# A change to a kernel

A Trainium2 kernel in Tile. Each change is traced through the code before it is run; then its result is given, and at the end why.

## The reference

~~~python
import numpy as np
def setup_inputs():
    batch, m, k, n = 16, 512, 512, 512
    return {
        "x": np.random.randn(batch, m, k).astype(np.float32),
        "weight": np.random.randn(k, n).astype(np.float32),
        "scale": np.float32(0.125),
        "mask": (np.triu(np.ones((m, n))) == 0).astype(np.float32),
    }
def reference(x: np.ndarray, weight: np.ndarray, scale: float,
              mask: np.ndarray) -> np.ndarray:
    y = scale * np.matmul(x, weight)
    y = np.where(mask == 1, y, -1e9)
    y_max = np.max(y, axis=-1, keepdims=True)
    y_exp = np.exp(y - y_max)
    return (y_exp / np.sum(y_exp, axis=-1, keepdims=True)).astype(np.float32)
import numpy as _np_drawn
_drawn = setup_inputs
def setup_inputs():
    _np_drawn.random.seed(199779177)
    return _drawn()
~~~

## The kernel

This version passes the check below.

~~~python
from contextlib import ExitStack
import concourse.bass as bass
import concourse.tile as tile
from concourse import bass_utils, mybir
from concourse._compat import with_exitstack
FP32 = mybir.dt.float32
BF16 = mybir.dt.bfloat16
AF = mybir.ActivationFunctionType
ALU = mybir.AluOpType
MASK_NEG = -512.0
P = 128
BUFS = 8
WARM = 12
LINE = 128
@with_exitstack
def kernel_body(
    ctx: ExitStack,
    tc: tile.TileContext,
    x: bass.AP,
    weight: bass.AP,
    scale: float,
    mask: bass.AP,
    out: bass.AP,
):
    nc = tc.nc
    B, M, K = x.shape
    K2, N = weight.shape
    assert K == K2 and N == 512 and K == 512 and M == 512 and B % 4 == 0
    KT = K // P
    T = 4
    E = 4
    Q = M // P
    U = B
    PASSES = U // BUFS
    x_r = x.rearrange("(c e) (q p t) k -> c q p e (t k)", e=E, q=Q, t=T)
    out_r = out.rearrange("(c e) (q p t) n -> c q p e (t n)", e=E, q=Q, t=T)
    section = ctx.enter_context(ExitStack())
    section.enter_context(tc.tile_critical(no_gpsimd_drain=True))
    def sbuf(name, shape, dtype):
        return ctx.enter_context(nc.sbuf_tensor(name, shape, dtype))[:]
    def psum(name, shape, dtype):
        return ctx.enter_context(nc.psum_tensor(name, shape, dtype))[:]
    s_end = nc.alloc_semaphore("s_end")
    sems = []
    def sem(name, *dims):
        if dims:
            return [sem(f"{name}{i}", *dims[1:]) for i in range(dims[0])]
        sems.append(nc.alloc_semaphore(name))
        return sems[-1]
    ident_bf = sbuf("ident_bf", [P, P], BF16)
    w_f32 = sbuf("w_f32", [P, KT, N], FP32)
    w_bf = sbuf("w_bf", [P, KT, N], BF16)
    diag_f32 = sbuf("diag_f32", [P, Q, P], FP32)
    diag_bf = sbuf("diag_bf", [P, Q, P], BF16)
    spread = sbuf("spread", [P, T, P], BF16)
    zeros = sbuf("zeros", [P, N], BF16)
    ots = [sbuf(f"ot{i}", [P, T, N], FP32) for i in range(BUFS)]
    xfs = [sbuf(f"xf{i}", [P, T, K], FP32) for i in range(BUFS)]
    xb = sbuf("xb", [P, T, K], BF16)
    xts = [sbuf(f"xt{i}", [P, KT, T, P], BF16) for i in range(2)]
    rsums = [sbuf(f"rsum{i}", [P, T], FP32) for i in range(BUFS)]
    rinvs = [sbuf(f"rinv{i}", [P, T], FP32) for i in range(BUFS)]
    pts = [psum(f"pt{i}", [P, 2, T, P], BF16) for i in range(2)]
    pys = [psum(f"py{t}", [P, N], FP32) for t in range(T)]
    idle = psum("idle", [P, N], FP32)
    s_issued = sem("s_issued")
    s_x = sem("s_x", BUFS)
    s_o = sem("s_o", BUFS)
    s_mask = sem("s_mask", Q)
    s_w, s_wbf, s_zero, s_fill = sem("s_w"), sem("s_wbf"), sem("s_zero"), sem("s_fill")
    s_ident, s_spread, s_diag, s_pool = sem("s_ident"), sem("s_spread"), sem("s_diag"), sem("s_pool")
    s_cast = sem("s_cast", Q)
    s_pta, s_ptb = sem("s_pta", Q), sem("s_ptb", Q)
    s_eva, s_evv = sem("s_eva", Q), sem("s_evv", Q)
    s_py = sem("s_py", Q, T)
    s_exp = sem("s_exp", Q, T)
    s_inv, s_mul = sem("s_inv", BUFS), sem("s_mul", BUFS)
    s_norm = sem("s_norm")
    def quarter(u):
        return Q - 1 - u % Q
    def load(u):
        b = u % BUFS
        nc.sync.dma_start(xfs[b].rearrange("p t k -> p (t k)"), x_r[u // Q, quarter(u)]).then_inc(s_x[b], 16)
    def load_mask(q):
        r = slice(q * P, (q + 1) * P)
        nc.sync.dma_start(diag_f32[:, q], mask[r, r]).then_inc(s_mask[q], 16)
    load(0)
    nc.sync.dma_start(w_f32, weight.rearrange("(p kt) n -> p kt n", kt=KT)).then_inc(s_w, 16)
    load_mask(3)
    load(1)
    load(2)
    load(3)
    load_mask(2)
    load(4)
    load_mask(1)
    load(5)
    load_mask(0)
    load(6)
    load(7)
    nc.sync.wait_ge(s_fill, 1)
    for u in range(U):
        b = u % BUFS
        nc.sync.wait_ge(s_norm, u + 1)
        nc.sync.dma_start(out_r[u // Q, quarter(u)], ots[b].rearrange("p t n -> p (t n)")).then_inc(
            s_o[b] if u + BUFS < U else s_end, 16
        )
        if u + BUFS < U:
            load(u + BUFS)
    nc.sync.sem_inc(s_issued, 1)
    steps = 0
    def pool_step(ins):
        nonlocal steps
        ins.then_inc(s_pool, 1)
        steps += 1
        nc.gpsimd.wait_ge(s_pool, steps)
    def fill(b):
        NC = (quarter(b) + 1) * P
        if NC < N:
            pool_step(nc.gpsimd.memset(ots[b][:, :, NC:], 0.0))
        if NC == P:
            pool_step(nc.gpsimd.memset(ots[b][0:E, 0, NC:], 1.0 / N))
    pool_step(nc.gpsimd.memset(ident_bf, 0.0))
    nc.gpsimd.affine_select(
        out=ident_bf,
        in_=ident_bf,
        compare_op=ALU.not_equal,
        fill=1.0,
        base=0,
        pattern=[[-1, P]],
        channel_multiplier=1,
    ).then_inc(s_ident, 1)
    for s in (s_eva[Q - 1], s_evv[Q - 1], *s_exp[Q - 2], *s_exp[Q - 1]):
        nc.gpsimd.sem_inc(s, 1)
    for s in s_o:
        nc.gpsimd.sem_inc(s, 16)
    for b in range(BUFS // 2):
        fill(b)
    for j in range(Q):
        q = quarter(j)
        nc.gpsimd.wait_ge(s_mask[q], 16)
        pool_step(
            nc.gpsimd.tensor_scalar(
                out=diag_bf[:, q],
                in0=diag_f32[:, q],
                scalar1=-MASK_NEG,
                scalar2=MASK_NEG,
                op0=ALU.mult,
                op1=ALU.add,
            )
        )
        nc.gpsimd.sem_inc(s_diag, 1)
        if j == 0:
            for b in range(BUFS // 2, BUFS):
                fill(b)
            nc.gpsimd.sem_inc(s_fill, 1)
    nc.gpsimd.wait_ge(s_issued, 1)
    nums = sorted(s.num for s in sems)
    assert nums == list(range(nums[0], nums[0] + len(nums)))
    nc.gpsimd.sem_clear(range(nums[0], nums[0] + len(nums)))
    vector = nc.vector
    def cast(u, k, m):
        vector.wait_ge(s_x[u % BUFS], m * 16)
        vector.tensor_copy(xb, xfs[u % BUFS]).then_inc(s_cast[u % Q], 1)
    def evict_v(u, k):
        vector.wait_ge(s_ptb[u % Q], k)
        vector.tensor_copy(xts[u % 2][:, 2:4], pts[1]).then_inc(s_evv[u % Q], 1)
    def normalise(u, k, m):
        b, j = u % BUFS, u % Q
        NC = (quarter(u) + 1) * P
        ot = ots[b][:, :, :NC]
        vector.wait_ge(s_exp[j][T - 1], k + 1 if j >= Q - 2 else k)
        vector.reciprocal(rinvs[b], rsums[b]).then_inc(s_inv[b], 1)
        vector.wait_ge(s_inv[b], m)
        mul = vector.tensor_tensor(
            out=ot, in0=ot, in1=rinvs[b].unsqueeze(2).to_broadcast([P, T, NC]), op=ALU.mult
        )
        if NC == P:
            mul.then_inc(s_mul[b], 1)
            vector.wait_ge(s_mul[b], m)
            vector.memset(ots[b][0:E, 0, :NC], 1.0 / N).then_inc(s_norm, 1)
        else:
            mul.then_inc(s_norm, 1)
    vector.addr_align(LINE, max_nops=0)
    vector.memset(zeros, 0.0).then_inc(s_zero, 1)
    cast(0, 1, 1)
    evict_v(0, 1)
    vector.wait_ge(s_w, 16)
    vector.tensor_copy(w_bf[:, 0:2], w_f32[:, 0:2]).then_inc(s_wbf, 1)
    cast(1, 1, 1)
    evict_v(1, 1)
    cast(2, 1, 1)
    with vector.Fori(1, PASSES + 1) as m:
        ks = [m * 2 + (i - 1) for i in range(3)]
        ks.append(None)
        for j in range(BUFS):
            def ahead():
                evict_v(j + 2, ks[(j + 2) // Q])
                if j + 3 < BUFS:
                    cast(j + 3, None, m)
            def far():
                if j + 2 >= BUFS:
                    evict_v(j + 2, ks[(j + 2) // Q])
                cast(j + 3, None, m + 1)
            if j + 2 < BUFS:
                ahead()
            if j + 3 >= BUFS:
                with vector.If(m < PASSES):
                    far()
            normalise(j, ks[j // Q], m)
    scalar = nc.scalar
    def evict_s(u, k):
        scalar.wait_ge(s_pta[u % Q], k)
        scalar.copy(xts[u % 2][:, 0:2], pts[0]).then_inc(s_eva[u % Q], 1)
    scalar.addr_align(LINE, max_nops=0)
    scalar.wait_ge(s_ident, 1)
    scalar.copy(
        spread.rearrange("k t (p e) -> k t p e", e=E),
        ident_bf.rearrange("k (p t) -> k t p", t=T).unsqueeze(3).to_broadcast([P, T, P // T, E]),
    ).then_inc(s_spread, 1)
    evict_s(0, 1)
    scalar.wait_ge(s_w, 16)
    scalar.copy(w_bf[:, 2:4], w_f32[:, 2:4]).then_inc(s_wbf, 1)
    with scalar.Fori(1, PASSES + 1) as m:
        ks = [m * 2 + (i - 1) for i in range(3)]
        for j in range(BUFS):
            if j + 1 < BUFS:
                evict_s(j + 1, ks[(j + 1) // Q])
            else:
                with scalar.If(m < PASSES):
                    evict_s(j + 1, ks[(j + 1) // Q])
            NC = (quarter(j) + 1) * P
            scalar.wait_ge(s_o[j], m * 16)
            for t in range(T):
                scalar.wait_ge(s_py[j % Q][t], ks[j // Q])
                scalar.activation(
                    out=ots[j][:, t, :NC],
                    in_=pys[t][:, :NC],
                    func=AF.Exp,
                    bias=0.0,
                    scale=float(scale),
                    accum_out=rsums[j][:, t : t + 1],
                ).then_inc(s_exp[j % Q][t], 1)
    tensor = nc.tensor
    def transpose(j, k):
        tensor.wait_ge(s_cast[j], k)
        tensor.wait_ge(s_eva[j - 1], k)
        tensor.wait_ge(s_evv[j - 1], k)
        for kt in range(KT):
            for t in range(T):
                last = tensor.transpose(
                    pts[kt // 2][:, kt % 2, t],
                    xb[:, t].rearrange("p (k kt) -> p kt k", kt=KT)[:, kt],
                    ident_bf,
                )
            if kt % 2:
                last.then_inc((s_pta, s_ptb)[kt // 2][j], 1)
    def multiply(j, k):
        q = quarter(j)
        NC = (q + 1) * P
        tensor.wait_ge(s_diag, j + 1)
        for t in range(T):
            tensor.wait_ge(s_exp[j - 1][t], k)
            for kt in range(KT):
                tensor.matmul(
                    pys[t][:, :NC],
                    lhsT=xts[j % 2][:, kt, t],
                    rhs=w_bf[:, kt, :NC],
                    start=(kt == 0),
                    stop=(kt == KT - 1),
                )
            tensor.matmul(
                pys[t][:, q * P : NC],
                lhsT=spread[:, t],
                rhs=diag_bf[:, q],
                start=False,
                stop=True,
                skip_group_check=True,
            ).then_inc(s_py[j][t], 1)
    def spin(n):
        with tensor.Fori(0, n // 4):
            for _ in range(4):
                tensor.matmul(idle, lhsT=zeros[:, :P], rhs=zeros, start=True, stop=True)
    with tensor.Fori(0, U // Q + 2) as k:
        with tensor.If(k > 0):
            with tensor.If(k < 2):
                tensor.wait_ge(s_zero, 1)
                spin(WARM)
                tensor.wait_ge(s_ident, 1)
            with tensor.If(k < U // Q + 1):
                transpose(0, k)
            with tensor.If(k > 1):
                tensor.wait_ge(s_eva[Q - 1], k)
                tensor.wait_ge(s_evv[Q - 1], k)
                multiply(Q - 1, k)
            with tensor.If(k < 2):
                spin(8)
                tensor.wait_ge(s_spread, 1)
                tensor.wait_ge(s_wbf, 2)
            with tensor.If(k < U // Q + 1):
                for j in range(1, Q):
                    transpose(j, k)
                    multiply(j - 1, k)
    section.close()
    with tc.tile_critical(no_gpsimd_drain=True):
        nc.sync.wait_ge(s_end, 16 * BUFS)
        nc.sync.sem_clear(s_end)
    nc.release_semaphore(s_end)
    for s in sems:
        nc.release_semaphore(s)
_INS = ['x', 'weight', 'scale', 'mask']
_OUTS = [((16, 512, 512), 'float32')]
_NUMBERS = {'scale': 0.125}
def kernel(**inputs):
    import numpy as _np
    import concourse.bacc as _bacc
    import concourse.tile as _tile
    from concourse import mybir as _mybir
    from concourse.bass_utils import run_bass_kernel_spmd as _run
    nc = _bacc.Bacc("TRN2", target_bir_lowering=False, num_devices=1)
    arrays, args = {}, []
    for name in _INS:
        if name in _NUMBERS:
            args.append(_NUMBERS[name])
            continue
        a = _np.ascontiguousarray(inputs[name])
        if a.dtype.kind in "iu":
            a = a.astype(_np.int64)
        arrays[f"in_{name}_dram"] = a
        args.append(nc.dram_tensor(f"in_{name}_dram", a.shape, _mybir.dt.from_np(a.dtype), kind="ExternalInput").ap())
    for i, (shape, dtype) in enumerate(_OUTS):
        dt = _mybir.dt.from_np(_np.dtype(dtype))
        args.append(nc.dram_tensor(f"out_{i}_dram", shape, dt, kind="ExternalOutput").ap())
    with _tile.TileContext(nc) as tc:
        kernel_body(tc, *args)
    r = _run(nc, [arrays], core_ids=[0])
    got = tuple(r.results[0][f"out_{i}_dram"] for i in range(len(_OUTS)))
    return got[0]
~~~

## The check

Each version is built for the chip and then run in the instruction-level simulator with its race detector on. The run must end, and the outputs must be finite and agree with the reference within bounds. A version can fail by a data race, a semaphore race, a deadlock, NaN or inf, wrong values, a read of memory that it has not written, or a refusal by the build. The simulator fills memory that was never written with NaN and refuses most reads of bytes that still belong to an earlier tile. Tile gives a tile its slot at its first write; tiles of one tag take their slots in the order in which the code first writes them, while other ready work may be reordered; a deadlock over slots is found when the kernel is built.

## Change 1, to the kernel above

~~~diff
--- before.py
+++ after.py
@@ -9,7 +9,8 @@
 ALU = mybir.AluOpType
 MASK_NEG = -512.0
 P = 128
-BUFS = 8
+X_BUFS = 11
+OUT_BUFS = 8
 WARM = 12
 LINE = 128
 @with_exitstack
@@ -31,7 +32,6 @@
     E = 4
     Q = M // P
     U = B
-    PASSES = U // BUFS
     x_r = x.rearrange("(c e) (q p t) k -> c q p e (t k)", e=E, q=Q, t=T)
     out_r = out.rearrange("(c e) (q p t) n -> c q p e (t n)", e=E, q=Q, t=T)
     section = ctx.enter_context(ExitStack())
@@ -54,18 +54,18 @@
     diag_bf = sbuf("diag_bf", [P, Q, P], BF16)
     spread = sbuf("spread", [P, T, P], BF16)
     zeros = sbuf("zeros", [P, N], BF16)
-    ots = [sbuf(f"ot{i}", [P, T, N], FP32) for i in range(BUFS)]
-    xfs = [sbuf(f"xf{i}", [P, T, K], FP32) for i in range(BUFS)]
+    ots = [sbuf(f"ot{i}", [P, T, N], FP32) for i in range(OUT_BUFS)]
+    xfs = [sbuf(f"xf{i}", [P, T, K], FP32) for i in range(X_BUFS)]
     xb = sbuf("xb", [P, T, K], BF16)
     xts = [sbuf(f"xt{i}", [P, KT, T, P], BF16) for i in range(2)]
-    rsums = [sbuf(f"rsum{i}", [P, T], FP32) for i in range(BUFS)]
-    rinvs = [sbuf(f"rinv{i}", [P, T], FP32) for i in range(BUFS)]
+    rsums = [sbuf(f"rsum{i}", [P, T], FP32) for i in range(OUT_BUFS)]
+    rinvs = [sbuf(f"rinv{i}", [P, T], FP32) for i in range(OUT_BUFS)]
     pts = [psum(f"pt{i}", [P, 2, T, P], BF16) for i in range(2)]
     pys = [psum(f"py{t}", [P, N], FP32) for t in range(T)]
     idle = psum("idle", [P, N], FP32)
     s_issued = sem("s_issued")
-    s_x = sem("s_x", BUFS)
-    s_o = sem("s_o", BUFS)
+    s_x = sem("s_x", X_BUFS)
+    s_o = sem("s_o", OUT_BUFS)
     s_mask = sem("s_mask", Q)
     s_w, s_wbf, s_zero, s_fill = sem("s_w"), sem("s_wbf"), sem("s_zero"), sem("s_fill")
     s_ident, s_spread, s_diag, s_pool = sem("s_ident"), sem("s_spread"), sem("s_diag"), sem("s_pool")
@@ -74,38 +74,37 @@
     s_eva, s_evv = sem("s_eva", Q), sem("s_evv", Q)
     s_py = sem("s_py", Q, T)
     s_exp = sem("s_exp", Q, T)
-    s_inv, s_mul = sem("s_inv", BUFS), sem("s_mul", BUFS)
-    s_norm = sem("s_norm")
+    s_own, s_norm = sem("s_own"), sem("s_norm")
     def quarter(u):
         return Q - 1 - u % Q
+    def nth(u):
+        return u // Q + 1
+    def right(b):
+        return ots[b][:, :, (quarter(b) + 1) * P :]
     def load(u):
-        b = u % BUFS
+        b = u % X_BUFS
         nc.sync.dma_start(xfs[b].rearrange("p t k -> p (t k)"), x_r[u // Q, quarter(u)]).then_inc(s_x[b], 16)
     def load_mask(q):
         r = slice(q * P, (q + 1) * P)
         nc.sync.dma_start(diag_f32[:, q], mask[r, r]).then_inc(s_mask[q], 16)
     load(0)
+    load(1)
     nc.sync.dma_start(w_f32, weight.rearrange("(p kt) n -> p kt n", kt=KT)).then_inc(s_w, 16)
     load_mask(3)
-    load(1)
     load(2)
-    load(3)
-    load_mask(2)
-    load(4)
-    load_mask(1)
-    load(5)
-    load_mask(0)
-    load(6)
-    load(7)
-    nc.sync.wait_ge(s_fill, 1)
+    for u in range(3, X_BUFS):
+        load(u)
+        if u < Q + 2:
+            load_mask(Q + 1 - u)
+    nc.sync.wait_ge(s_fill, 3)
     for u in range(U):
-        b = u % BUFS
+        b = u % OUT_BUFS
         nc.sync.wait_ge(s_norm, u + 1)
         nc.sync.dma_start(out_r[u // Q, quarter(u)], ots[b].rearrange("p t n -> p (t n)")).then_inc(
-            s_o[b] if u + BUFS < U else s_end, 16
+            s_o[b] if u + OUT_BUFS < U else s_end, 16
         )
-        if u + BUFS < U:
-            load(u + BUFS)
+        if u + X_BUFS < U:
+            load(u + X_BUFS)
     nc.sync.sem_inc(s_issued, 1)
     steps = 0
     def pool_step(ins):
@@ -113,12 +112,6 @@
         ins.then_inc(s_pool, 1)
         steps += 1
         nc.gpsimd.wait_ge(s_pool, steps)
-    def fill(b):
-        NC = (quarter(b) + 1) * P
-        if NC < N:
-            pool_step(nc.gpsimd.memset(ots[b][:, :, NC:], 0.0))
-        if NC == P:
-            pool_step(nc.gpsimd.memset(ots[b][0:E, 0, NC:], 1.0 / N))
     pool_step(nc.gpsimd.memset(ident_bf, 0.0))
     nc.gpsimd.affine_select(
         out=ident_bf,
@@ -131,115 +124,106 @@
     ).then_inc(s_ident, 1)
     for s in (s_eva[Q - 1], s_evv[Q - 1], *s_exp[Q - 2], *s_exp[Q - 1]):
         nc.gpsimd.sem_inc(s, 1)
-    for s in s_o:
-        nc.gpsimd.sem_inc(s, 16)
-    for b in range(BUFS // 2):
-        fill(b)
+    for b in range(1, Q):
+        pool_step(nc.gpsimd.memset(right(b), 0.0))
+    nc.gpsimd.sem_inc(s_fill, 1)
+    nc.gpsimd.wait_ge(s_fill, 2)
+    for b in range(Q - 1, OUT_BUFS, Q):
+        pool_step(nc.gpsimd.memset(right(b)[0:E, 0], 1.0 / N))
+    nc.gpsimd.sem_inc(s_fill, 1)
     for j in range(Q):
         q = quarter(j)
         nc.gpsimd.wait_ge(s_mask[q], 16)
-        pool_step(
-            nc.gpsimd.tensor_scalar(
-                out=diag_bf[:, q],
-                in0=diag_f32[:, q],
-                scalar1=-MASK_NEG,
-                scalar2=MASK_NEG,
-                op0=ALU.mult,
-                op1=ALU.add,
-            )
-        )
-        nc.gpsimd.sem_inc(s_diag, 1)
-        if j == 0:
-            for b in range(BUFS // 2, BUFS):
-                fill(b)
-            nc.gpsimd.sem_inc(s_fill, 1)
+        nc.gpsimd.tensor_scalar(
+            out=diag_bf[:, q],
+            in0=diag_f32[:, q],
+            scalar1=-MASK_NEG,
+            scalar2=MASK_NEG,
+            op0=ALU.mult,
+            op1=ALU.add,
+        ).then_inc(s_diag, 1)
     nc.gpsimd.wait_ge(s_issued, 1)
     nums = sorted(s.num for s in sems)
     assert nums == list(range(nums[0], nums[0] + len(nums)))
     nc.gpsimd.sem_clear(range(nums[0], nums[0] + len(nums)))
     vector = nc.vector
-    def cast(u, k, m):
-        vector.wait_ge(s_x[u % BUFS], m * 16)
-        vector.tensor_copy(xb, xfs[u % BUFS]).then_inc(s_cast[u % Q], 1)
-    def evict_v(u, k):
-        vector.wait_ge(s_ptb[u % Q], k)
+    def cast(u):
+        b = u % X_BUFS
+        vector.wait_ge(s_x[b], 16 * (u // X_BUFS + 1))
+        vector.tensor_copy(xb, xfs[b]).then_inc(s_cast[u % Q], 1)
+    def evict_v(u):
+        vector.wait_ge(s_ptb[u % Q], nth(u))
         vector.tensor_copy(xts[u % 2][:, 2:4], pts[1]).then_inc(s_evv[u % Q], 1)
-    def normalise(u, k, m):
-        b, j = u % BUFS, u % Q
+    def normalise(u):
+        b, j = u % OUT_BUFS, u % Q
         NC = (quarter(u) + 1) * P
         ot = ots[b][:, :, :NC]
-        vector.wait_ge(s_exp[j][T - 1], k + 1 if j >= Q - 2 else k)
-        vector.reciprocal(rinvs[b], rsums[b]).then_inc(s_inv[b], 1)
-        vector.wait_ge(s_inv[b], m)
+        vector.wait_ge(s_exp[j][T - 1], nth(u) + (j >= Q - 2))
+        vector.reciprocal(rinvs[b], rsums[b]).then_inc(s_own, 1)
+        vector.wait_ge(s_own, 2 * u + 1)
         mul = vector.tensor_tensor(
             out=ot, in0=ot, in1=rinvs[b].unsqueeze(2).to_broadcast([P, T, NC]), op=ALU.mult
         )
         if NC == P:
-            mul.then_inc(s_mul[b], 1)
-            vector.wait_ge(s_mul[b], m)
+            mul.then_inc(s_own, 1)
+            vector.wait_ge(s_own, 2 * u + 2)
             vector.memset(ots[b][0:E, 0, :NC], 1.0 / N).then_inc(s_norm, 1)
         else:
             mul.then_inc(s_norm, 1)
+            vector.sem_inc(s_own, 1)
     vector.addr_align(LINE, max_nops=0)
-    vector.memset(zeros, 0.0).then_inc(s_zero, 1)
-    cast(0, 1, 1)
-    evict_v(0, 1)
-    vector.wait_ge(s_w, 16)
-    vector.tensor_copy(w_bf[:, 0:2], w_f32[:, 0:2]).then_inc(s_wbf, 1)
-    cast(1, 1, 1)
-    evict_v(1, 1)
-    cast(2, 1, 1)
-    with vector.Fori(1, PASSES + 1) as m:
-        ks = [m * 2 + (i - 1) for i in range(3)]
-        ks.append(None)
-        for j in range(BUFS):
-            def ahead():
-                evict_v(j + 2, ks[(j + 2) // Q])
-                if j + 3 < BUFS:
-                    cast(j + 3, None, m)
-            def far():
-                if j + 2 >= BUFS:
-                    evict_v(j + 2, ks[(j + 2) // Q])
-                cast(j + 3, None, m + 1)
-            if j + 2 < BUFS:
-                ahead()
-            if j + 3 >= BUFS:
-                with vector.If(m < PASSES):
-                    far()
-            normalise(j, ks[j // Q], m)
+    with vector.Fori(0, 2) as n, vector.If(n > 0):
+        vector.memset(zeros, 0.0).then_inc(s_zero, 1)
+        cast(0)
+        evict_v(0)
+        cast(1)
+        evict_v(1)
+        vector.wait_ge(s_w, 16)
+        vector.tensor_copy(w_bf[:, 0:2], w_f32[:, 0:2]).then_inc(s_wbf, 1)
+        cast(2)
+        for u in range(U):
+            if u + 2 < U:
+                evict_v(u + 2)
+            if u + 3 < U:
+                cast(u + 3)
+            normalise(u)
     scalar = nc.scalar
-    def evict_s(u, k):
-        scalar.wait_ge(s_pta[u % Q], k)
+    def evict_s(u):
+        scalar.wait_ge(s_pta[u % Q], nth(u))
         scalar.copy(xts[u % 2][:, 0:2], pts[0]).then_inc(s_eva[u % Q], 1)
     scalar.addr_align(LINE, max_nops=0)
-    scalar.wait_ge(s_ident, 1)
-    scalar.copy(
-        spread.rearrange("k t (p e) -> k t p e", e=E),
-        ident_bf.rearrange("k (p t) -> k t p", t=T).unsqueeze(3).to_broadcast([P, T, P // T, E]),
-    ).then_inc(s_spread, 1)
-    evict_s(0, 1)
-    scalar.wait_ge(s_w, 16)
-    scalar.copy(w_bf[:, 2:4], w_f32[:, 2:4]).then_inc(s_wbf, 1)
-    with scalar.Fori(1, PASSES + 1) as m:
-        ks = [m * 2 + (i - 1) for i in range(3)]
-        for j in range(BUFS):
-            if j + 1 < BUFS:
-                evict_s(j + 1, ks[(j + 1) // Q])
-            else:
-                with scalar.If(m < PASSES):
-                    evict_s(j + 1, ks[(j + 1) // Q])
-            NC = (quarter(j) + 1) * P
-            scalar.wait_ge(s_o[j], m * 16)
+    with scalar.Fori(0, 2) as n, scalar.If(n > 0):
+        scalar.wait_ge(s_ident, 1)
+        scalar.copy(
+            spread.rearrange("k t (p e) -> k t p e", e=E),
+            ident_bf.rearrange("k (p t) -> k t p", t=T).unsqueeze(3).to_broadcast([P, T, P // T, E]),
+        ).then_inc(s_spread, 1)
+        scalar.wait_ge(s_zero, 1)
+        for b in range(Q + 1, OUT_BUFS):
+            NF = N - (quarter(b) + 1) * P
+            fill = scalar.copy(right(b), zeros[:, :NF].unsqueeze(1).to_broadcast([P, T, NF]))
+        fill.then_inc(s_fill, 1)
+        evict_s(0)
+        evict_s(1)
+        scalar.wait_ge(s_w, 16)
+        scalar.copy(w_bf[:, 2:4], w_f32[:, 2:4]).then_inc(s_wbf, 1)
+        for u in range(U):
+            b, j = u % OUT_BUFS, u % Q
+            NC = (quarter(u) + 1) * P
+            if 0 < u < U - 1:
+                evict_s(u + 1)
+            if u >= OUT_BUFS:
+                scalar.wait_ge(s_o[b], 16 * (u // OUT_BUFS))
             for t in range(T):
-                scalar.wait_ge(s_py[j % Q][t], ks[j // Q])
+                scalar.wait_ge(s_py[j][t], nth(u))
                 scalar.activation(
-                    out=ots[j][:, t, :NC],
+                    out=ots[b][:, t, :NC],
                     in_=pys[t][:, :NC],
                     func=AF.Exp,
                     bias=0.0,
                     scale=float(scale),
-                    accum_out=rsums[j][:, t : t + 1],
-                ).then_inc(s_exp[j % Q][t], 1)
+                    accum_out=rsums[b][:, t : t + 1],
+                ).then_inc(s_exp[j][t], 1)
     tensor = nc.tensor
     def transpose(j, k):
         tensor.wait_ge(s_cast[j], k)
@@ -294,15 +278,18 @@
                 multiply(Q - 1, k)
             with tensor.If(k < 2):
                 spin(8)
-                tensor.wait_ge(s_spread, 1)
-                tensor.wait_ge(s_wbf, 2)
             with tensor.If(k < U // Q + 1):
                 for j in range(1, Q):
                     transpose(j, k)
+                    if j == 1:
+                        with tensor.If(k < 2):
+                            spin(4)
+                            tensor.wait_ge(s_spread, 1)
+                            tensor.wait_ge(s_wbf, 2)
                     multiply(j - 1, k)
     section.close()
     with tc.tile_critical(no_gpsimd_drain=True):
-        nc.sync.wait_ge(s_end, 16 * BUFS)
+        nc.sync.wait_ge(s_end, 16 * OUT_BUFS)
         nc.sync.sem_clear(s_end)
     nc.release_semaphore(s_end)
     for s in sems:
~~~

### Trace

1. The diff, hunk by hunk.
- Constants: `BUFS = 8` becomes `X_BUFS = 11` and `OUT_BUFS = 8`; `PASSES` goes.
- Buffers: `xfs` and `s_x` have 11 entries; `ots`, `rsums`, `rinvs` and `s_o` keep 8.
- `s_inv` and `s_mul` give way to a single `s_own`. Helpers `nth` and `right` are new.
- Sync queue: loads reordered, 11 up front, `wait_ge(s_fill, 3)`, reload `load(u + X_BUFS)`.
- Pool: `fill` goes, the initial `s_o` increments go, memsets are split with ACT through `s_fill`, and `s_diag` sits on the `tensor_scalar`.
- Vector and scalar: unrolled over u, inside `Fori(0, 2)` with `If(n > 0)`.
- Scalar: fills `right(5..7)` from `zeros`, and does `evict_s(1)` early.
- Tensor: the `s_spread` and `s_wbf` waits move after `transpose(1)`, behind `spin(4)`.

2. Space, per partition: ident 256, w_f32 8192, w_bf 4096, diag_f32 2048, diag_bf 1024, spread 1024, zeros 1024, ots 65536, xfs 11 × 8192 = 90112, xb 4096, xts 8192, rsums and rinvs 256. The sum is 185856 bytes, or 181.5 KiB, below the roughly 208 KiB usable that the Trainium skill's SBUF page gives. PSUM is unchanged at 7 banks. Semaphores in `sems` number 86, against 98 before, all taken by the same allocator calls. Fits.

3. Loads. `load(0..10)` fill slots 0..10, and masks 3, 2, 1, 0 are all issued (u=3 gives 2, u=4 gives 1, u=5 gives 0). Reloads happen for u=0..4: `load(11..15)` into slots 0..4. Can a reload overwrite `xfs[u]` before its cast? It follows `nc.sync.wait_ge(s_norm, u + 1)`. The vector queue runs `cast(u)` before `normalise(u)`, whose last compute instruction increments `s_norm`. The Vector queue is strict FIFO, so the cast has read. `cast(11)` waits for 16 × 2 = 32 on `s_x[0]`; the first 16 were fully awaited by `cast(0)` before the second DMA went out, so no two transfers share that semaphore in flight. `cast(10)` waits for 16 and `cast(15)` for 32 on `s_x[4]`. Correct.

4. Output slots. The initial +16 on `s_o` is gone. Does the wait follow? `if u >= OUT_BUFS: scalar.wait_ge(s_o[b], 16 * (u // OUT_BUFS))` waits for 16 at u=8..15. Stores u=0..7 satisfy `u + OUT_BUFS < U` and increment `s_o[b]`; stores 8..15 go to `s_end`, 8 × 16 = 128, matching `16 * OUT_BUFS`. `rsums[b]` is rewritten only after that wait, which follows the normalisation of u−8.

5. Right-hand fills. Widths: b=1,5 have 128 columns, 2,6 have 256, 3,7 have 384; 0 and 4 have none, and both ranges skip them. Pool zeroes 1..3 with a wait after each, then `sem_inc(s_fill, 1)`. ACT copies zeros to 5, 6, 7 and increments only on the last; ACT is FIFO, so the last completion covers 5 and 6. Can Pool's `wait_ge(s_fill, 2)` be met wrongly? Only Pool's own first increment and ACT's one exist before it, and Pool's third comes after; both are needed. Then Pool writes 1/N into slots 3 and 7: slot 3 was zeroed and awaited, slot 7 is ordered by the ACT increment. Sync's wait for 3 covers all of it. Activations write `:NC` only, so the right part survives reuse.

6. The source `zeros` is written by the vector memset with `s_zero`; ACT waits `s_zero >= 1` before reading. The operand `[P, T, NF]` has a zero step in its middle dimension, an SBUF read, legal in form, and bf16 to fp32 is an ordinary ACT copy. No clash with the PE's reads of `zeros`, which are also reads.

7. `s_own`. Entering trip u the full count is 2u. `reciprocal` adds one, and the wait is 2u+1. For NC != P, `mul` goes out and `vector.sem_inc(s_own, 1)` gives 2u+2, possibly before `mul` completes. Does anything take that count for the multiply? The next wait is 2u+3, and it needs the next reciprocal; the data path of `mul` is signalled by `s_norm`. At u=3 the multiply itself adds one, the wait is 8 = 2·3+2, and every increment is needed to get there. At u=15 the wait is 32. No wait can be met early.

8. `s_exp` thresholds. `s_exp[2]` and `s_exp[3]` start at 1, so `nth(u) + (j >= Q - 2)` is 1 for u=0, 2 for u=2, 5 for u=15. `s_py[j][t]` is incremented once per unit, so `nth(u)` holds: 1 for u=3, issued in tensor trip k=2, and 4 for u=15.

9. Vector trips. Prologue: cast 0, evict 0, cast 1, evict 1, weight half, cast 2. Trip 0: evict 2, cast 3, normalise 0. Trip 12: evict 14, cast 15. Trip 13: evict 15, no cast. Trips 14 and 15 only normalise. Each cast overwrites `xb` after the previous unit's `s_ptb`, which rides on that unit's final transpose. Safe.

10. Scalar trips. Evicts 0 and 1 come first; `0 < u < U - 1` gives evicts 2..15 at u=1..14. Does any evict overwrite an `xts` still being read? `evict_s(2)` needs `transpose(2)`, queued on PE after `multiply(0)`, and MATMULs complete in program order. `evict_s(1)` uses the other buffer.

11. Is there a start-up cycle? PE at k=1: `transpose(0)`, spin, `transpose(1)`, then waits for spread and `s_wbf >= 2`. Both weight copies come after evict 1 on their engines, and evict 1 needs only `transpose(1)`, which needs `s_cast[1]`, `s_eva[0]` and `s_evv[0]`. ACT's fill before evict 0 needs only ident and `s_zero`, and vector's first instruction supplies the latter. Pool's wait at `s_fill` 2 delays `s_diag` but ACT reaches its fill without `s_diag`. With the old position of the waits, early evict 1 would have stuck; the move makes it consistent. `w_bf`, `spread` and `diag_bf` are first read in `multiply(0)`, behind those waits and `s_diag`.

12. `s_diag` without a step wait: four `tensor_scalar` on distinct q, none reading another's output, so the Q7 caution about consecutive Pool instructions does not bite. An instruction completes only when all eight cores are done and each core is FIFO, so counts arrive in order.

13. The final clear. After `s_norm` 16 sync raises `s_issued`. All `s_o` increments were awaited by ACT before units 8..15, all `s_x` by casts, `s_own` at 32 by the vector, `s_fill` at 3 by sync, the last `s_eva[3]` and `s_evv[3]` (5) by PE at k=5, `s_diag` 4 by PE. The `Fori(0, 2)` bodies run once only, at n=1, so no count doubles. Nothing outlives the clear.

14. Weighing: no fault was found in values, order or counts. The riskiest new access is Pool's 1/N memset on slot 7 after ACT's zero copy, closed by `nc.gpsimd.wait_ge(s_fill, 2)`. Remaining doubt lies in how strictly the detector reads `s_own` and `s_fill`, each mixing two kinds of increments. The forecast is a pass.

Verdict before the run: it passes the check (chance of passing: 87 in 100).

### Result

The version passed the check. It also gave the right result on a Trainium2 chip.

## Why change 1 passed

A near version deadlocked:

~~~text
DeadlockException: Deadlock detected!
simulate(): machine quiescent with 24 timeline(s) still parked — deadlock:
  core 0 I-149: parked on SemWait { wait: SyncWait { sync_type: semaphore, id: 101, ant_name: Some("s_issued"), wait_mode: sem_ge_imm, wait_value: Some(1), wait_reg: None }, receive_overhead_ns: 8 }
  core 0 I-166: parked on SemWait { wait: SyncWait { sync_type: semaphore, id: 142, ant_name: Some("s_ptb1"), wait_mode: sem_ge_imm, wait_value: Some(1), wait_reg: None }, receive_overhead_ns: 7 }
[cut]
~~~

From that version to this one:

~~~diff
--- before.py
+++ after.py
@@ -279,9 +279,12 @@
             with tensor.If(k < 2):
                 spin(8)
-                tensor.wait_ge(s_spread, 1)
-                tensor.wait_ge(s_wbf, 2)
             with tensor.If(k < U // Q + 1):
                 for j in range(1, Q):
                     transpose(j, k)
+                    if j == 1:
+                        with tensor.If(k < 2):
+                            spin(4)
+                            tensor.wait_ge(s_spread, 1)
+                            tensor.wait_ge(s_wbf, 2)
                     multiply(j - 1, k)
     section.close()
~~~

The fragile place is start-up. Vector runs `evict_v(1)`, and ACT runs `evict_s(1)`, before its half of the weight copy; each half increments `s_wbf`. Both evictions need `transpose(1, 1)`, whose last transposes increment `s_pta[1]` and `s_ptb[1]`.

On the in-order tensor queue, `tensor.wait_ge(s_wbf, 2)` now stands after that transpose, inside `if j == 1:`, and before `multiply(0, 1)`, the first reader of `w_bf`. The transpose itself needs only `s_cast[1]`, `s_eva[0]` and `s_evv[0]`, all produced before either engine's weight copy.

In the near version that wait stood before the j loop. PE waited for the weight copies, the copies stood behind the evictions, and the evictions waited for `transpose(1, 1)`: a cycle. Its message fits: I-166 is parked on `s_ptb1` at 1, the wait in `evict_v(1)`, and I-149 is Pool's final `s_issued` wait, a consequence. The PE and ACT parks are in the cut part, so they are inferred from the code.

The kernel before the change could keep the wait early, because there both weight copies preceded the eviction of unit 1.

The deciding rule, from the code: on an in-order queue, a wait may not precede the instruction that its producer needs.

The trace in hindsight. Step 11 decided it: it found that both weight copies follow evict 1, that evict 1 needs only `transpose(1)`, and that with the waits in their old position "early evict 1 would have stuck". The near version's `s_ptb1` park bears this out.



Step 14 names the 1/N memset on slot 7 as riskiest, while the near failure lay at step 11's place. Its doubt about how strictly the detector reads `s_own` and `s_fill` is settled for the simulator: neither was reported. The right result on the chip is a separate run.

To carry over. When evictions on two engines are moved ahead of copies that the tensor queue waits for, check that the tensor queue issues the transposes feeding those evictions before that wait.
